# A change to a kernel

A Trainium2 kernel in raw Bass. Each change is traced through the code before it is run; then its result is given, and at the end why.

## The inputs

From the reference program:

~~~python
D_MODEL = 1024
BATCH = 1
SEQ = 512
DEPTH = 1
DEC_BATCH = 8
DEC_SEQ = 8
PAST_LEN = 4096
PAGE_SIZE = 128
BRANCH_W = 512
CHUNK = 128
GM_GROUPS = 8
GM_HD = BRANCH_W // GM_GROUPS
RW_HEADS = 8
RW_HD = BRANCH_W // RW_HEADS
RW_W_LORA = 64
RW_A_LORA = 64
RW_G_LORA = 128
RW_COLS = 3 * BRANCH_W + RW_W_LORA + RW_A_LORA + RW_G_LORA
XA_HEADS = 4
XA_HD = BRANCH_W // XA_HEADS
N_MEM = 256
N_BRANCH = 3
IN_COLS = 2 * BRANCH_W + RW_COLS + BRANCH_W + N_BRANCH * D_MODEL
IN_SPLITS = (BRANCH_W, 2 * BRANCH_W, 2 * BRANCH_W + RW_COLS, 3 * BRANCH_W + RW_COLS)
RW_SPLITS = (BRANCH_W, 2 * BRANCH_W, 3 * BRANCH_W, 3 * BRANCH_W + RW_W_LORA,
             3 * BRANCH_W + RW_W_LORA + RW_A_LORA)
N_GROUPS = 4
EXP_PER_GROUP = 8
EXP_TOPK = 2
EXP_FF = 512
RMS_EPS = 1e-6
LN_EPS = 1e-5
GN_EPS = 64e-5
kernel_name = "hybrid_gmlp_rwkv7_memxattn_hiermoe_step"
~~~

The reference program's inputs, by name, type and shape:

~~~text
x_prompt: float32 [1, 512, 1024]
x_sample: float32 [8, 8, 1024]
state_rwkv_S: float32 [1, 8, 8, 64, 64]
state_rwkv_shift: float32 [1, 8, 1792]
cache_mem_k: float32 [1, 8, 256, 4, 128]
cache_mem_v: float32 [1, 8, 256, 4, 128]
mem_prompt: float32 [1, 256, 1024]
norm1_g: float32 [1, 1024]
w_in: float32 [1, 1024, 6400]
gate_b: float32 [1, 3072]
gm_ln_g: float32 [1, 512]
gm_ln_b: float32 [1, 512]
gm_ws: float32 [1, 8, 128, 128]
gm_bs: float32 [1, 8, 128]
rw_mu: float32 [1, 1792]
rw_w0: float32 [1, 512]
rw_w2: float32 [1, 64, 512]
rw_a0: float32 [1, 512]
rw_a2: float32 [1, 64, 512]
rw_g2: float32 [1, 128, 512]
rw_k_k: float32 [1, 512]
rw_k_a: float32 [1, 512]
rw_r_k: float32 [1, 8, 64]
rw_lnx_g: float32 [1, 512]
rw_lnx_b: float32 [1, 512]
xa_wk: float32 [1, 1024, 512]
xa_wv: float32 [1, 1024, 512]
w_branch: float32 [1, 3, 512, 1024]
w_out: float32 [1, 1024, 1024]
norm2_g: float32 [1, 1024]
rg_w: float32 [1, 1024, 4]
rg_b: float32 [1, 4]
re_w: float32 [1, 4, 1024, 8]
re_b: float32 [1, 4, 8]
e_wg: float32 [1, 4, 8, 1024, 512]
e_wu: float32 [1, 4, 8, 1024, 512]
e_wd: float32 [1, 4, 8, 512, 1024]
final_g: float32 [1024]
~~~

## The kernel

This version passes the check below. Parts that the changes do not touch are left out, as marked.

~~~python
from contextlib import ExitStack
import concourse.bass as bass
import concourse.mybir as mybir
import numpy as np
from concourse.alu_op_type import AluOpType as ALU
ACT = mybir.ActivationFunctionType
AX = mybir.AxisListType
F32 = mybir.dt.float32
F32R = mybir.dt.float32r
I32 = mybir.dt.int32
U32 = mybir.dt.uint32
D = 1024
# ... lines 13 to 18 left out
NB = W // 128
TILES = [(128 * t, 128) for t in range(SEQ // 128)] + [(SEQ, NS)]
C = 64
# ... lines 22 to 47 left out
        self.sem, self.names, self.at, self.ahead = sem, list(names), {}, ahead
# ... lines 49 to 52 left out
    def done(self, instruction, name):
        assert self.names[self.next % len(self.names)] == name, (self.names[self.next % len(self.names)], name)
        self.next += 1
        instruction.then_inc(self.sem, 1)
    def wait(self, engine, name, i=0):
        value = i * len(self.names) + (self.ahead * len(self.names) + self.at[name])
        if isinstance(i, int):
            engine.wait_ge(self.sem, value)
        else:
            await_round(engine, self.sem, value)
# ... lines 63 to 66 left out
        self.engine, self.sem, self.base, self.n = engine, sem, 0, 0
        self.per, self.rounds = 0, 0
# ... lines 69 to 73 left out
        self.start, self.per = self.base + self.n, per
# ... lines 75 to 80 left out
    def add(kind, src, width, parts, tiles=KD):
# ... lines 82 to 103 left out
def build(nc, x_prompt, x_sample, state_rwkv_S, state_rwkv_shift, cache_mem_k, cache_mem_v, mem_prompt,
# ... lines 105 to 110 left out
    with ctx:
# ... lines 112 to 124 left out
        banks8 = ctx.enter_context(nc.psum_tensor("bank", [128, 8, 512], F32))
        psum = [banks8[:, b, :] for b in range(8)]
# ... lines 127 to 140 left out
        before = sb("before", [128, 128])
# ... lines 142 to 195 left out
        sx = [sb(f"sx{n}", [128, 4, NB, C], F32, at) for n, at in enumerate(set_at)]
# ... lines 197 to 364 left out
        UV_ORDER = [4, 0, 1, 2, 3]
        UV = [(k, t) for k in ("u", "v") for t in UV_ORDER]
        pe_u = Steps(sem("pe_u"), [(k, t) for k, t in UV if t != UV_ORDER[-1]])
        act_u = Steps(sem("act_u"), [x for k in ("u", "v") for x in [("part", k), (k, 0), (k, 4), (k, 1), (k, 2), (k, 3)]])
        dve_u = Steps(sem("dve_u"), ["u", "v"])
        TG = [(t, g) for t in range(5) for g in range(2)]
        pe_n1 = Steps(sem("pe_n1"), [("turned", *tg) for tg in TG] + ["par"])
        def both(name, t):
            return [(name, t, 0), (name, t, 1)]
        act_n1 = Steps(sem("act_n1"), ["table", ("sq", 0), ("root", 0), ("sq", 1), ("root", 1)] + both("hi", 0)
                       + [("sq", 2), ("root", 2)] + both("hi", 1) + [("sq", 3), ("root", 3)] + both("hi", 2) + [("sq", 4), ("root", 4)]
                       + both("hi", 3) + both("hi", 4) + ["par", "bs"])
        dve_n1 = Steps(sem("dve_n1"), ["clear", ("xn", 0), ("xn", 1)] + both("lo", 0) + [("xn", 2)] + both("lo", 1) + [("xn", 3)] + both("lo", 2)
                       + [("xn", 4)] + both("lo", 3) + both("lo", 4) + ["ok"])
        TURN_BANK = [0, 1, 2, 3, 4, 5, 6, 4, 5, 6]
        MIX = [12, 13, 4, 5, 6, 7, 0, 1, 2, 3, 8, 9, 10, 11]
        ROW0 = [12, 4, 6, 0, 2, 8, 10]
        unit_of_row = {ROW0[u] + m: (u, m) for u in range(RWKV_UNITS) for m in range(2)}
        ZA = [(w, b) for b in range(NB) for w in ("z", "a")]
        pe_r = Steps(sem("pe_r"), ["shift_in"] + ZA + ["heads"] + [("norm", b) for b in range(NB)]
                     + [f"shift_out{n}" for n in range(4)])
        act_r = Steps(sem("act_r"), [("t", 12), ("t", 13), "tanh", "gd"] + ZA[0:2] + [("t", 4), ("t", 5)] + ZA[2:6]
                      + [("sq", 0), ("sq", 1), ("t", 6), ("t", 7)] + ZA[6:8] + [("sq", 2), ("sq", 3), "root"]
                      + [("t", 0), ("t", 1)] + [("e1", b) for b in range(NB)] + [("t", 2), ("t", 3)] + [("m", b) for b in range(NB)]
                      + [("e3", b) for b in range(NB)] + [("t", b) for b in range(8, 12)] + [("row", n) for n in range(4)])
        dve_r = Steps(sem("dve_r"), ["prev"] + [("mixed", b) for b in MIX[0:6]] + [("sum", b) for b in range(NB)] + ["floor", "norm"]
                      + [("kkn", 0), ("b0", 0), ("kkn", 1), ("b0", 1), ("mixed", 0), ("kkn", 2), ("b0", 2), ("mixed", 1)]
                      + [("kkn", 3), ("b0", 3), ("mixed", 2), ("mixed", 3)] + [(w, b) for w in ("kf", "rk") for b in range(NB)]
                      + [("done", b) for b in range(NB)] + ["ends", "last"] + [("mixed", b) for b in range(8, 12)])
        pool_r = Steps(sem("pool_r"), [("last", b) for b in MIX])
        SMP = NC
        PAIRS = [(SMP, 0), (1, 2), (3, 4), (5, 6), (7,)]
        ROUNDS = len(PAIRS) + 1
        place_of = {c: (it, a) for it, pair_ in enumerate(PAIRS) for a, c in enumerate(pair_)}
        set_of = {c: 2 * (it % 2) + a for c, (it, a) in place_of.items()}
        levels_of = {c: 3 if c == SMP else 6 for c in place_of}
        lane = [[pair_[a] for pair_ in PAIRS if len(pair_) > a] for a in range(2)]
        def before_in_lane(c):
            it, a = place_of[c]
            return PAIRS[it - 1][a] if it else None
# ... lines 405 to 411 stand in the diff
        FIRST = [("x", SMP), ("x", 0), ("xturn", SMP), ("u", 0), ("u", SMP), ("y", 0), ("s", 0), ("y", SMP),
                 ("sn", 0), ("sn", 1), ("sn", 2), ("sn", 3)]
        STATE = FIRST + [x for c in range(1, NC) for x in [("x", c), ("u", c), ("y", c), ("s", c)]]
        pe_st = Steps(sem("pe_st"), [("s0", b) for b in range(NB)] + STATE + ["sfin"])
        act_st = Steps(sem("act_st"), [("s0", b) for b in range(NB)] + [x for x in STATE if x[0] != "s"] + ["sfin"])
        dve_st = Steps(sem("dve_st"), ["bw"] + [("spread", b) for b in range(NB)] + [("s", 0)]
                       + [("scale", b) for b in range(NB)] + [("s", c) for c in range(1, NC)])
        pe_gn = Steps(sem("pe_gn"), [("mean", 0), ("bonus", 0), ("var", 0), ("bonus", 1), ("scale", 0), ("g", 0),
                                     ("mean", 1), ("bonus", 2), ("mean", 2), ("var", 1), ("var", 2), ("g", 1),
                                     ("scale", 1), ("scale", 2), ("g", 2)])
        act_gn = Steps(sem("act_gn"), [("sq", 0), ("root", 0), ("affine", 0), ("sq", 1), ("sq", 2), "xsm", "roots",
                                       ("affine", 1), ("affine", 2)])
        dve_gn = Steps(sem("dve_gn"), [("centre", 0), ("bv", 0), ("var", 0), ("inverse", 0), ("bv", 1), ("unit", 0), ("add", 0), ("o", 0),
                                       ("centre", 1), ("bv", 2), ("centre", 2), "xsm", "vars", "inverses",
                                       ("unit", 1), ("unit", 2), ("add", 1), ("add", 2), ("o", 1), ("o", 2)])
        LATE = {1: slice(256, 448), 2: slice(448, NT)}
        pe_g = Steps(sem("pe_g"), ["w0", "w1", "ws"] + [("s", t) for t in range(5)] + [("turned", t) for t in range(5)])
        act_g = Steps(sem("act_g"), ["w0", "w1", "ws", "root"] + [("o", t) for t in range(5)])
        dve_g = Steps(sem("dve_g"), ["var"] + [("vn", t) for t in range(5)] + [("o", t) for t in range(5)])
        pool_g = Steps(sem("pool_g"), ["zero", "causal"])
        MG = [(m, g) for g in range(2) for m in range(2)]
        pe_q = Steps(sem("pe_q"), ["half0", "half1"])
        pe_x = Steps(sem("pe_x"), [("mem", *x) for x in MG] + ["kt0", "kt1"]
                     + [("score", 0), ("score", 1), ("score", 2), ("turned", 0), ("score", 3), ("turned", 1), ("o", 0), ("turned", 2),
                        ("o", 1), ("turned", 3), ("o", 2), ("skt", 0), ("o", 3)]
                     + [("skt", b) for b in range(1, DB)] + ["sscore", "sturned", "sback"])
        act_x = Steps(sem("act_x"), [("hi", *x) for x in MG] + ["kt0", "kt1", ("p", 0), ("p", 1)]
                      + [("turned", 0), ("p", 2), ("turned", 1), ("o", 0), ("p", 3), ("turned", 2), ("o", 1), ("turned", 3), ("o", 2),
                         ("skt", 0), ("o", 3)]
                      + [("skt", b) for b in range(1, DB)] + ["sp", "sturned", "sv", "so"])
        pe_v = Steps(sem("pe_v"), [("v", b) for b in range(DB)])
        dve_x = Steps(sem("dve_x"), [("lo", *x) for x in MG] + ["qm", ("max", 0), ("max", 1), ("p", 0), ("max", 2), ("turned", 0), ("p", 1), ("max", 3),
                                                                   ("turned", 1), ("p", 2), ("turned", 2), ("p", 3), ("turned", 3)]
                      + [("skt", b) for b in range(DB)] + ["smax", "sp", "sturned"])
        act_m = Steps(sem("act_m"), [("oh", n) for n in range(3)] + [("mh", d) for d in range(KD)])
        dve_m = Steps(sem("dve_m"), [("ol", n) for n in range(3)] + [("ml", d) for d in range(KD)])
        w_in_v = w_in[0].rearrange("(k p) n -> p k n", p=128)
        g2_loaded, wr_loaded, x2_stored, far_stored, listed = (sem(n) for n in ("g2_loaded", "wr_loaded", "x2_stored", "far_stored", "listed"))
        tab_loaded, fg_loaded = sem("tab_loaded"), sem("fg_loaded")
        eslot_loaded = [[sem(f"eslot{n}_half{f}_loaded") for f in range(2)] for n in range(NSLOT)]
# ... lines 452 to 484 left out
        def moe_sp(sp):
            def load(e, n, halves=(0, 1)):
                slot = (3 * e + n) % NSLOT
                for f in halves:
# ... lines 489 to 563 left out
        def out_act(act, c):
# ... lines 565 to 574 left out
            def turned(t):
# ... lines 576 to 581 left out
                act_o.done(act.activation(hT[:, t % 2, :, 0:tn], psum[1 + t % 2][:, :].rearrange("p (k n) -> p k n", n=128)[:, :, 0:tn],
                                          ACT.Copy), ("ht", c, t))
# ... lines 584 to 593 left out
        def out_dve(dve, c):
            cols = slice(512 * c, 512 * c + 512)
# ... lines 596 to 719 left out
        def moe_act(act, seq):
# ... lines 721 to 734 left out
            for i in range(2):
                act.activation(wsel[:, i, 0:SEQ], psum[6 - 2 * i][:, :], ACT.Copy)
            act_t.done(act.activation(wsel[:, :, SEQ:NT], psum[5][:, 0:2 * NS].rearrange("p (i n) -> p i n", i=2), ACT.Copy), "weights")
# ... lines 738 to 760 left out
        def moe_dve(dve, seq):
# ... lines 762 to 899 left out
            for t, (_, tn) in enumerate(TILES):
# ... lines 901 to 903 left out
                for c in range(2):
                    cols = slice(512 * c, 512 * c + 512)
# ... lines 906 to 985 left out
        def general_act(act):
            dve_e.wait(act, ("h", EX - 1))
            with act.If(some_overflow(act)):
                with act.Fori(0, EX) as e:
                    with act.Fori(0, MORE) as j:
# ... lines 991 to 994 left out
                        act_n.done(act.activation(ht[0][:, :, :], psum[3][:, 0:256].rearrange("p (f n) -> p f n", n=CAP), ACT.Copy), "ht")
# ... lines 996 to 1165 left out
        def _(pe):
            def unit(u, between=None, parts=(0, 1)):
# ... lines 1168 to 1174 left out
                if kind in ("rwkv", "q", "merge"):
                    def rows(tile0, wcols, nk, xh_, xl_, m):
                        for part, cols in ((pair(u, m)[:, 0, 0:256], slice(0, 256)), (pair(u, m)[:, 1, 0:320], slice(256, NT))):
# ... lines 1178 to 1285 left out
            PARTS = (slice(0, 256), slice(256, NT))
            def rwkv_part(u, m, n):
# ... lines 1288 to 1290 left out
                for k in range(KD):
                    w_ = slice(256 * k + 128 * m, 256 * k + 128 * m + 128)
# ... lines 1293 to 1368 left out
                    if t >= 0:
                        (dve_evac if t % 2 else act_evac).wait(pe, t // 2)
                    for n in range(2) if u else (1,):
                        mm = rwkv_part(u, m, n)
                        if m == 1 and n == 1:
                            mm.then_inc(unit_used, 1)
                        between(u, 2 * m + n)
            def each_head():
                for b in range(NB):
                    for p in (0, 64):
                        yield b, slice(p, p + 64)
            def head(bank, q, b):
                return psum[bank][q, 64 * b:64 * b + 64]
            def head2(bank, q, b):
                return psum[bank][q, 256 + 64 * b:320 + 64 * b]
            def lower(c):
                for b, q in each_head():
                    mm = pe.matmul(head2(4, q, b) if place_of[c][1] else head(4, q, b), ra[q, b, c, 1, :],
                                   bb[q, b, C * c:C * c + C], start=True, stop=True)
                pe_c[place_of[c][1]].done(mm, ("m", c))
            def upper(c, what, bank, lhs):
                for b, q in each_head():
                    mm = pe.matmul(psum[bank][q, :].rearrange("p (x b n) -> p b x n", x=2, n=C)[:, b], lhs(q, b), ra[q, b, c, :, :],
                                   start=True, stop=True)
                pe_c[place_of[c][1]].done(mm, (what, c))
            def scores(it):
                pair_ = PAIRS[it]
                if it == 0:
                    dve_r.wait(pe, "last")
                    act_evac.wait(pe, RWKV_UNITS - 1)
                    dve_evac.wait(pe, RWKV_UNITS - 1)
                elif it == 2:
                    act_st.wait(pe, ("sn", 0))
                else:
                    for a, c in enumerate(PAIRS[it - 1]):
                        dve_c[a].wait(pe, ("m", c))
                for c in pair_:
                    lower(c)
                for what in ("mt", "mk"):
# ... lines 1408 to 1414 stand in the diff
                            upper(c, "mt", 2 * a, lambda q, b: bb[q, b, C * c:C * c + C])
                        else:
                            upper(c, "mk", 2 * a + 1, lambda q, b: pt[q, NB + b, C * c:C * c + C])
            def level(c, n):
                a, t, last = place_of[c][1], sx[set_of[c]], levels_of[c] - 1
                if n == 0:
# ... lines 1421 to 1434 stand in the diff
                if c == SMP:
                    dve_st.wait(pe, "bw")
                    dve_r.wait(pe, ("mixed", 11))
                else:
                    act_turn.wait(pe, TURNS[n - 1])
                if c == 1:
                    act_turn.wait(pe, ("vb", 0))
                if c == 3:
                    act_st.wait(pe, ("sn", 1))
                for b, q in each_head():
                    pe.matmul(head(5, q, b), pt[q, 2 * NB + b, C * c:C * c + C], i64[q, :], start=True, stop=True)
                for b, q in each_head():
                    mm = pe.matmul(head2(5, q, b), bw[q, b, :] if c == SMP else bb[q, b, C * c:C * c + C], i64[q, :],
                                   start=True, stop=True)
                pe_turn.done(mm, ("vb", c))
            def turn_kt(it):
                act_turn.wait(pe, ("vb", PAIRS[it][0]))
                for a, c in enumerate(PAIRS[it]):
                    for b, q in each_head():
                        mm = pe.matmul((head2 if a else head)(5, q, b), kw[q, b, :] if c == SMP else pt[q, NB + b, C * c:C * c + C],
                                       i64[q, :], start=True, stop=True)
                pe_turn.done(mm, ("kt", it))
            def ready(c):
                act_turn.wait(pe, ("vb", c))
                dve_c[place_of[c][1]].wait(pe, ("level", c, levels_of[c] - 1))
            def x_of(c, bank):
                ready(c)
                if c > 0:
                    dve_st.wait(pe, ("s", c - 1))
                    act_st.wait(pe, ("sn", 2) if c == 1 else ("y", c - 1))
                for b, q in each_head():
                    mm = pe.matmul(head(bank, q, b), rkm[set_of[c]][q, 1, b, :], vb[set_of[c]][q, 0, b, :], start=True, stop=(c == 0))
                    if c > 0:
                        mm = pe.matmul(head(bank, q, b), ra[q, b, c, 1, :], st[q, b, :], start=False, stop=True)
                pe_st.done(mm, ("x", c))
            def u_of(c, bank, src):
                for b, q in each_head():
                    mm = pe.matmul(head(bank, q, b), sx[set_of[c]][q, 3, b, :], src[q, b, :], start=True, stop=True)
                pe_st.done(mm, ("u", c))
            def y_of(c, bank):
                n = set_of[c]
                for b, q in each_head():
                    pe.matmul(head(bank, q, b), vb[n][q, 0, b, :], rkm[n][q, 0, b, :], start=True, stop=False)
                    mm = pe.matmul(head(bank, q, b), ut[q, b, :], sx[n][q, 0, b, :], start=False, stop=(c == 0))
                    if c > 0:
                        mm = pe.matmul(head(bank, q, b), st[q, b, :], ra[q, b, c, 0, :], start=False, stop=True)
                pe_st.done(mm, ("y", c))
            def s_of(c, bank):
                act_turn.wait(pe, ("kt", place_of[c][0]))
                for b, q in each_head():
                    pe.matmul(head(bank, q, b), kt[set_of[c]][q, b, :], vb[set_of[c]][q, 0, b, :], start=True, stop=False)
                    mm = pe.matmul(head(bank, q, b), vb[set_of[c]][q, 1, b, :], ut[q, b, :], start=False, stop=True)
                pe_st.done(mm, ("s", c))
            def each_sample(bank, x, terms):
                for b in range(NB):
                    for n, (lhs, rhs) in enumerate(terms):
                        for p in (0, 64):
                            pe.matmul(head(bank, slice(p, p + 64), b), lhs[p:p + 64, b, :], rhs[p:p + 64, b, :], start=(n == 0),
# ... lines 1493 to 1499 left out
            def sample_x(bank):
                ready(SMP)
                act_st.wait(pe, ("s0", NB - 1))
                n = set_of[SMP]
                pe_st.done(each_sample(bank, 1, [(vb[n][:, 0], rkm[n][:, 1])]), ("x", SMP))
            def sample_turn(bank):
                for b, q in each_head():
                    mm = pe.matmul(head(bank, q, b), xs_c[q, b, :], i64[q, :], start=True, stop=True)
                pe_st.done(mm, ("xturn", SMP))
            def sample_y(bank):
                n = set_of[SMP]
                pe_st.done(each_sample(bank, 0, [(vb[n][:, 0], rkm[n][:, 0]), (us_t, sx[n][:, 0])]), ("y", SMP))
            def sample_s(b, bank):
                n = set_of[SMP]
# ... lines 1514 to 1566 left out
            for it in range(ROUNDS):
# ... lines 1568 to 1570 left out
                for n in range(6):
                    for c in pair_:
                        if n < levels_of[c]:
                            level(c, n)
# ... lines 1575 to 1592 left out
                    elif it == 1:
# ... lines 1594 to 1602 left out
                        elif n == 2:
# ... lines 1604 to 1607 left out
                            for a, c in enumerate(pair_):
                                dve_c[a].wait(pe, ("m", c))
# ... lines 1610 to 1638 left out
                    if it == 4:
                        if n == 0:
                            act_c[1].wait(pe, ("p", 6, 4))
                            dve_c[1].wait(pe, ("level", 6, 5))
# ... lines 1643 to 1654 left out
                        elif n == 3:
                            dve_c[0].wait(pe, ("m", NC - 1))
# ... lines 1657 to 1668 left out
                    if it == 5:
                        if n == 0:
                            act_c[0].wait(pe, ("p", 7, 4))
                            dve_c[0].wait(pe, ("level", 7, 5))
# ... lines 1673 to 1683 left out
            for b, q in each_head():
                mm = pe.matmul(head(6, q, b), st[q, b, :], i64[q, :], start=True, stop=True)
# ... lines 1686 to 1868 left out
        def heads3(ap):
            return ap.rearrange("p (h n) -> p h n", n=64)
        @block.scalar
        def _(act):
            seq = Sequence(act, act_seq)
            upto = split_plan()
            def split(u):
# ... lines 1876 to 1878 left out
                act.activation(unit_high(u), unit_raw(u), ACT.Copy).then_inc(hi_ready, 1)
# ... lines 1880 to 1887 left out
            def high(t):
                t0, tn = TILES[t]
                for g in range(2):
                    pe_n1.wait(act, ("turned", t, g))
                    act_n1.done(act.activation(xnh[:, 4 * g:4 * g + 4, t0:t0 + tn],
                                               psum[TURN_BANK[2 * t + g]][:, :].rearrange("p (k n) -> p k n", n=128)[:, :, 0:tn],
                                               ACT.Copy), ("hi", t, g))
# ... lines 1895 to 1906 left out
            act_n1.done(act.activation(par[:, 0:P_OK], psum[7][:, 0:P_OK], ACT.Copy), "par")
            act_n1.done(act.activation(bs_t[:, :], psum[7][:, 128:128 + GG], ACT.Copy), "bs")
            dve_n1.wait(act, "ok")
            def keep(b):
# ... lines 1911 to 1916 left out
                act.activation(mix[n % 2][:, 0:SEQ], pt[:, b, 1:SEQ + 1], ACT.Copy, scale=keep_)
                act_r.done(act.activation(mix[n % 2][:, SEQ:NT].rearrange("p (s t) -> p s t", t=DS), samples(b)[:, :, 1:DS + 1],
                                          ACT.Copy, scale=keep_), ("t", b))
# ... lines 1920 to 1928 left out
            for u in range(RWKV_UNITS):
                upto(min(u + 3, RWKV_UNITS), split)
                act.wait_ge(unit_used, u + 1)
                act.activation(two(pt[:, ROW0[u], 1:SEQ + 1]), rwkv_pair(u, 0)[:, :, 0:256], ACT.Copy)
                act_evac.done(act.activation(samples(ROW0[u])[:, :, 1:DS + 1],
                                             rwkv_pair(u, 0)[:, 1, 256:320].rearrange("p (s t) -> p s t", t=DS), ACT.Copy), u)
                keep(ROW0[u])
                keep(ROW0[u] + 1)
                if u == 0:
                    dve_r.wait(act, ("mixed", 12))
                    act_r.done(act.activation(pt[0:64, 12, 0:NT], pt[0:64, 12, 0:NT], ACT.Tanh), "tanh")
                    dve_r.wait(act, ("mixed", 13))
                    act_r.done(act.activation(pt[:, 13, 0:NT], pt[:, 13, 0:NT], ACT.Sigmoid), "gd")
                    for n in (0, 1):
                        decay_or_rate(n)
                elif u == 1:
                    for n in (2, 3, 4, 5):
                        decay_or_rate(n)
                    for b in (0, 1):
                        square(b)
                elif u == 2:
                    for n in (6, 7):
                        decay_or_rate(n)
                    for b in (2, 3):
                        square(b)
                    dve_r.wait(act, "floor")
                    act_r.done(act.activation(nrm[:, :, :], nrm[:, :, :], ACT.Sqrt), "root")
                elif u == 3:
                    pe_r.wait(act, "shift_in")
                    for b in range(NB):
                        dve_r.wait(act, ("sum", b))
                        act.activation(e1[:, b, 0:NC * (C + 1)].rearrange("p (c n) -> p c n", n=C + 1)[:, :, 1:C + 1],
                                       sig[b][:, 0:SEQ].rearrange("p (c n) -> p c n", n=C), ACT.Exp, scale=-DECAY)
                        act_r.done(act.activation(e1[:, b, NC * (C + 1):E1W].rearrange("p (c n) -> p c n", n=DS + 1)[:, :, 1:DS + 1],
                                                  sig[b][:, SEQ:NT].rearrange("p (c n) -> p c n", n=DS), ACT.Exp, scale=-DECAY), ("e1", b))
                elif u == 4:
                    for b in range(NB):
                        dve_r.wait(act, ("b0", b))
                        act_r.done(act.activation(aa[b][:, :], aa[b][:, :], ACT.Identity, bias=par[:, P_OK + b:P_OK + b + 1],
                                                  scale=par[:, P_KA + b:P_KA + b + 1]), ("m", b))
                    for b in range(NB):
                        act_r.wait(act, ("e1", b))
                        act_r.done(act.activation(sig[b][:, :], sig[b][:, :], ACT.Exp, scale=DECAY), ("e3", b))
            def halves(bank):
                return psum[bank][:, :].rearrange("p (x b n) -> p x b n", x=2, n=C)
# ... lines 1974 to 1986 stand in the diff
            def y_row(c):
                return o_rw[:, :, C * c:C * c + C]
            def sample_state(b, bank):
                pe_st.wait(act, ("sn", b))
                act_st.done(act.activation(sout[:, :, b, :], heads3(psum[bank][:, :]), ACT.Copy), ("sn", b))
            def turned_vb(c):
                pe_turn.wait(act, ("vb", c))
                act_turn.done(act.activation(vb[set_of[c]][:, :, :, :], halves(5), ACT.Copy), ("vb", c))
            def turned_kt(it):
                pe_turn.wait(act, ("kt", it))
                for a, c in enumerate(PAIRS[it]):
                    last = act.activation(kt[set_of[c]][:, :, :], halves(5)[:, a], ACT.Copy)
                act_turn.done(last, ("kt", it))
            for it in range(ROUNDS):
                pair_ = PAIRS[it] if it < len(PAIRS) else ()
                for n in range(6):
                    for c in pair_:
                        if n < levels_of[c] - 1:
                            power(c, n)
                    if pair_ and n == 0:
                        turned_vb(pair_[0])
                    if pair_ and n == 1:
                        turned_kt(it)
                    if n == 2 and len(pair_) > 1:
                        turned_vb(pair_[1])
                    if it == 0:
                        if n < NB:
                            pe_st.wait(act, ("s0", n))
                            act_st.done(act.activation(s0t[:, n, :, :], heads3(psum[6 + n % 2][:, :]), ACT.Copy), ("s0", n))
                        else:
                            for r in (2 * n - 8, 2 * n - 7):
                                pe_r.wait(act, f"shift_out{r}")
                                w_ = min(512, RW - 512 * r)
                                act_r.done(act.activation(sho[:, 512 * r:512 * r + w_], psum[6 + r % 2][0:9, 0:w_], ACT.Copy), ("row", r))
                    elif it == 1:
                        if n == 0:
                            state(xs_c[:, :, :], 6, ("x", SMP))
                            state(xt[:, :, :], 7, ("x", 0))
                        elif n == 1:
                            state(xs_t[:, :, :], 6, ("xturn", SMP))
# ... lines 2027 to 2067 left out
            act_gn.done(act.activation(xsm[:, :, 0:NS], xnh[:, :, SEQ:NT].bitcast(F32), ACT.Copy), "xsm")
# ... lines 2069 to 2071 left out
            act_st.done(act.activation(sfin[:, :, :], heads3(psum[6][:, 0:256]), ACT.Copy), "sfin")
# ... lines 2073 to 2078 left out
            for kind, dst in (("u", ug), ("v", vg)):
# ... lines 2080 to 2085 left out
                act_u.done(act.activation(dst[0:NS, 4, :], psum[bank_of[4]][64:64 + NS, :], ACT.Copy), ("part", kind))
# ... lines 2087 to 2097 left out
            for n in range(2):
                pe_g.wait(act, f"w{n}")
                act_g.done(act.activation(wt[:, 4 * n:4 * n + 4, :], psum[n][:, :].rearrange("p (g n) -> p g n", n=128),
                                          ACT.Copy), f"w{n}")
            pe_g.wait(act, "ws")
            act_g.done(act.activation(wst[:, :, :], psum[2][0:NS, :].rearrange("p (g n) -> p g n", n=NS), ACT.Copy), "ws")
            dve_g.wait(act, "var")
            act_g.done(act.activation(mv[:, :, 1], mv[:, :, 1], ACT.Sqrt), "root")
            for u in range(first_unit["q"], first_unit["q"] + 2):
# ... lines 2107 to 2109 left out
                act.activation(two(qt[:, 2 * n, 0:SEQ]), prompt_of(u, 0), ACT.Copy)
                act_evac.done(act.activation(qt[:, 2 * n, SEQ:NT], sample_of(u, 0), ACT.Copy), u)
            act.wait_ge(stored, 16 * (4 + NB))
            for n, (m, g) in enumerate(MG):
                pe_x.wait(act, ("mem", m, g))
                act_x.done(act.activation(mth[:, 4 * g:4 * g + 4, 128 * m:128 * m + 128],
                                          psum[n][:, :].rearrange("p (k n) -> p k n", n=128), ACT.Copy), ("hi", m, g))
            for t, (t0, tn) in enumerate(TILES):
                pe_g.wait(act, ("turned", t))
                act_g.done(act.activation(o_gm[:, :, t0:t0 + tn],
                                          psum[5 + t % 3][:, :].rearrange("p (b n) -> p b n", n=128)[:, :, 0:tn], ACT.Copy), ("o", t))
            upto(first_unit["wv"] + 2, split)
            act.wait_ge(unit_used, first_unit["wk"] + 2)
            act_evac.done(act.activation(kn[:, :, :], banks8[:, WIDE_BANK["wk"][0]:WIDE_BANK["wk"][0] + 2, :], ACT.Copy),
                          first_unit["wk"] + 1)
            upto(first_unit["merge"] + 1, split)
            for m in range(2):
                pe_x.wait(act, f"kt{m}")
                act_x.done(act.activation(ktm[:, :, 128 * m:128 * m + 128],
                                          psum[6 + m][:, :].rearrange("p (x n) -> p x n", n=128), ACT.Copy), f"kt{m}")
# ... lines 2130 to 2135 left out
            def half_turned(t):
                pe_x.wait(act, ("turned", t))
                act_x.done(act.activation(prts[t % 2][:, 0:4, :], psum[2][:, :].rearrange("p (n t) -> p n t", t=128), ACT.Copy),
                           ("turned", t))
            def attended(t):
                pe_x.wait(act, ("o", t))
                act_x.done(act.activation(o_xa[:, :, 128 * t:128 * t + 128],
                                          psum[4 + t % 2][:, :].rearrange("p (x t) -> p x t", t=128), ACT.Copy), ("o", t))
            def half_keys(b):
                pe_x.wait(act, ("skt", b))
                act_x.done(act.activation(ktms[b % 2][:, 0:2, :], psum[SKT_BANK[b % 2]][:, :].rearrange("p (x n) -> p x n", n=NM), ACT.Copy),
# ... lines 2147 to 2150 left out
            act_evac.done(act.activation(vn[:, :, :], banks8[:, WIDE_BANK["wv"][0]:WIDE_BANK["wv"][0] + 2, :], ACT.Copy),
# ... lines 2152 to 2168 left out
            for m in range(2):
                last = act.activation(own_rows(m, 0), turned_rows(m, 0), ACT.Copy)
# ... lines 2171 to 2173 left out
            act_x.done(act.activation(prob[:, 0, :], psum[6][:, 0:256], ACT.Copy), "sv")
            pe_x.wait(act, "sback")
            act_x.done(act.activation(o_xa[:, :, SEQ:NT], psum[2][:, 0:XH * NS].rearrange("p (x t) -> p x t", t=NS),
                                      ACT.Copy), "so")
            act_x.wait(act, "so")
            for n, o in enumerate((o_gm, o_rw, o_xa)):
                act_m.done(act.activation(oh[:, NB * n:NB * n + NB, :], o[:, :, :], ACT.Copy), ("oh", n))
            for u in range(first_unit["merge"], first_unit["out"]):
# ... lines 2182 to 2192 left out
                if b == 2:
                    dve_evac.wait(act, u)
                    act_m.done(act.activation(mh[:, d, :], mt[:, d, :], ACT.Copy), ("mh", d))
# ... lines 2196 to 2200 left out
        def _(dve):
# ... lines 2202 to 2283 left out
                    dve_r.done(dve.tensor_tensor(bb[:, b, :], bb[:, b, :], sig[b][:, :], ALU.mult), ("done", b))
# ... lines 2285 to 2317 left out
                    unit_rows(2)
                    mixed(1)
                elif u == 4:
                    unit_rows(3)
                    mixed(2)
                    mixed(3)
                    for b in range(NB):
                        act_r.wait(dve, ("m", b))
                        dve_r.done(dve.tensor_tensor(pt[:, NB + b, 0:NT], pt[:, NB + b, 0:NT], aa[b][:, :], ALU.mult), ("kf", b))
                    for b in range(NB):
                        dve_r.wait(dve, ("kf", b))
                        dve_r.done(dve.scalar_tensor_tensor(row9(pt[:, b, 0:NT]), ra[:, b, :, 0, :], par[:, P_RK + b:P_RK + b + 1],
                                                            row9(pt[:, NB + b, 0:NT]), ALU.mult, ALU.mult), ("rk", b))
                elif u == 5:
                    decayed()
                elif u == 6:
                    mixed(8)
                    mixed(9)
            def four(ap):
                return ap.unsqueeze(1).to_broadcast([128, NB, C])
            def over_i(ap):
                return ap.unsqueeze(2).to_broadcast([128, NB, C])
            def halves(bank):
                return psum[bank][:, :].rearrange("p (x b n) -> p x b n", x=2, n=C)
            def masks(pair_):
                def m_of(c):
                    return 1 if c == SMP else 0
                def up_of(c):
                    return up[:, m_of(c), :, :].unsqueeze(2).to_broadcast([128, 2, NB, C])
                for a, c in enumerate(pair_):
                    for b_, c_ in enumerate(pair_):
                        pe_c[b_].wait(dve, ("m", c_))
                    dve_c[a].done(dve.tensor_tensor(sx[set_of[c]][:, 2, :, :], halves(4)[:, a], four(low_s[:, m_of(c), :]), ALU.mult), ("m", c))
                for a, c in enumerate(pair_):
                    pe_c[a].wait(dve, ("mt", c))
                    dve_c[a].done(dve.tensor_tensor(sx[set_of[c]][:, 0:2, :, :], halves(2 * a), up_of(c), ALU.mult), ("mt", c))
                for a, c in enumerate(pair_):
                    dve_c[a].wait(dve, ("mt", c))
                    dve_c[a].done(dve.tensor_tensor(sx[set_of[c]][:, 3, :, :], sx[set_of[c]][:, 1, :, :], four(i64[:, :]), ALU.add), ("x0", c))
                for a, c in enumerate(pair_):
# ... lines 2358 to 2367 stand in the diff
                if c == 0:
                    dve_st.done(dve.tensor_tensor(st[:, :, :], heads3(psum[bank][:, 0:256]), end, ALU.mult), ("s", c))
                else:
                    dve_st.wait(dve, ("s", c - 1))
                    seq(dve.tensor_tensor(st[:, :, :], st[:, :, :], heads3(psum[bank][:, 0:256]), ALU.add))
                    dve_st.done(dve.tensor_tensor(st[:, :, :], st[:, :, :], end, ALU.mult), ("s", c))
            own_ = own[:, :].unsqueeze(2).to_broadcast([128, DB, HD])
            def spread(b):
                act_turn.wait(dve, ("kt", 0))
                dve.tensor_tensor(bsp[:, b, :, :], vb[set_of[SMP]][:, 1, b, :].unsqueeze(1).to_broadcast([128, DB, HD]), own_, ALU.mult)
                dve_st.done(dve.tensor_tensor(ksp[:, b, :, :], kt[set_of[SMP]][:, b, :].unsqueeze(1).to_broadcast([128, DB, HD]),
                                              own_, ALU.mult), ("spread", b))
            seq(dve.memset(gnr[1][:, 0:2, :], 1.0))
            g0_banks = banks8[:, 2:4, :].rearrange("p x (b n) -> p x b n", n=256)
            def g0_rows(ap):
                return ap.rearrange("p (x b) n -> p x b n", b=2)
            def late_banks(part, bank):
                if part == 1:
                    return banks8[:, bank:bank + 2, 0:384].rearrange("p x (b n) -> p x b n", n=192)
                return psum[bank][:, :].rearrange("p (b n) -> p b n", n=128)
            def late_rows(part, ap):
                return g0_rows(ap) if part == 1 else ap
            def values(part):
                return late_rows(part, pt[:, 2 * NB:3 * NB, LATE[part]])
            o_late = {part: late_rows(part, o_rw[:, :, LATE[part]]) for part in (1, 2)}
            for it in range(ROUNDS):
                pair_ = PAIRS[it] if it < len(PAIRS) else ()
                masks(pair_)
                if it == 0:
                    mixed(10)
# ... lines 2398 to 2404 stand in the diff
                            spread(n - 2)
                    elif it == 1:
                        if n == 2:
                            state(0, 4)
                        elif n == 3:
                            pe_st.wait(dve, ("y", SMP))
                            act_st.wait(dve, ("s0", NB - 1))
                            for b in range(NB):
                                dve_st.done(dve.tensor_tensor(s0t[:, b, :, :], s0t[:, b, :, :],
                                                              wcs[:, b, :].unsqueeze(2).to_broadcast([128, DB, HD]), ALU.mult), ("scale", b))
                    else:
                        prev = PAIRS[it - 1]
                        if n % 3 == 2 and n // 3 < len(prev):
                            state(prev[n // 3], 7)
                    o0 = g0_rows(o_rw[:, :, 0:256])
                    if it == 4:
                        if n == 0:
                            pe_gn.wait(dve, ("mean", 0))
                            dve_gn.done(dve.tensor_tensor(o0, o0, g0_banks, ALU.subtract), ("centre", 0))
                        elif n == 1:
                            pe_gn.wait(dve, ("bonus", 0))
                            dve_gn.done(dve.tensor_tensor(g0_rows(gbv[0]), g0_banks, g0_rows(pt[:, 2 * NB:3 * NB, 0:256]), ALU.mult), ("bv", 0))
                        elif n == 2:
                            pe_gn.wait(dve, ("var", 0))
                            dve_gn.done(dve.tensor_scalar(gnr[0][:, :, :], psum[2][:, 0:16].rearrange("p (t h) -> p t h", h=8), GN_EPS, None, ALU.add),
                                        ("var", 0))
                        elif n == 3:
                            act_gn.wait(dve, ("root", 0))
                            dve_gn.done(dve.reciprocal(gnr[0][:, :, :], gnr[0][:, :, :]), ("inverse", 0))
                        elif n == 4:
                            pe_gn.wait(dve, ("bonus", 1))
                            dve_gn.done(dve.tensor_tensor(late_rows(1, gbv[1][:, :, :]), late_banks(1, 4), values(1), ALU.mult), ("bv", 1))
                            pe_gn.wait(dve, ("scale", 0))
                            dve_gn.done(dve.tensor_tensor(o0, o0, g0_banks, ALU.mult), ("unit", 0))
                        elif n == 5:
                            act_gn.wait(dve, ("affine", 0))
                            dve_gn.done(dve.tensor_tensor(o0, o0, g0_rows(gbv[0]), ALU.add), ("add", 0))
                            pe_gn.wait(dve, ("g", 0))
                            dve_gn.wait(dve, ("add", 0))
                            dve_gn.done(dve.tensor_tensor(o0, o0, g0_banks, ALU.mult), ("o", 0))
# ... lines 2445 to 2466 left out
                dve_gn.done(dve.tensor_tensor(o_late[part], o_late[part], late_rows(part, gbv[part][:, :, :]), ALU.add), ("add", part))
# ... lines 2468 to 2496 left out
            def gated(t):
# ... lines 2498 to 2502 left out
                seq(dve.tensor_tensor(heads3(gtmp[0:tn, :]), heads3(psum[4 + t % 4][0:tn, :]), bias, ALU.add))
# ... lines 2504 to 2511 left out
            for n, (m, g) in enumerate(MG):
                act_x.wait(dve, ("hi", m, g))
                cut = (slice(None), slice(4 * g, 4 * g + 4), slice(128 * m, 128 * m + 128))
# ... lines 2515 to 2642 left out
                pool_r.done(pool.tensor_copy(ends_p[:, b, :], pt[:, b, SEQ:585:9]), ("last", b))
# ... lines 2644 to 2678 left out
~~~

## The check

Each version is built for the chip and then run in the instruction-level simulator with its race detector on. The run must end, and the outputs must be finite and agree with the reference within bounds. A version can fail by a data race, a semaphore race, a deadlock, NaN or inf, wrong values, a read of memory that it has not written, or a refusal by the build. The simulator fills memory that was never written with NaN and refuses most reads of bytes that still belong to an earlier tile.

## Change 1, to the kernel above

~~~diff
--- before.py
+++ after.py
@@ -405,7 +405,7 @@
         pe_c = [Steps(sem(f"pe_c{a}"), [x for c in lane[a] for x in [("m", c), ("mt", c), ("mk", c)]
                                         + [("level", c, n) for n in range(levels_of[c])]]) for a in range(2)]
         dve_c = [Steps(sem(f"dve_c{a}"), [x for c in lane[a] for x in [("m", c), ("mt", c), ("x0", c), ("mk", c)]
-                                          + [("level", c, n) for n in range(1, levels_of[c])]]) for a in range(2)]
+                                          + [("level", c, n) for n in range(levels_of[c])]]) for a in range(2)]
         act_c = [Steps(sem(f"act_c{a}"), [("p", c, n) for c in lane[a] for n in range(levels_of[c] - 1)]) for a in range(2)]
         TURNS = [x for it, pair_ in enumerate(PAIRS) for x in [("vb", pair_[0]), ("kt", it)] + [("vb", c) for c in pair_[1:]]]
         pe_turn, act_turn = Steps(sem("pe_turn"), TURNS), Steps(sem("act_turn"), TURNS)
@@ -1408,7 +1408,7 @@
                     for a, c in enumerate(pair_):
                         o = before_in_lane(c)
                         if o is not None and what == "mt":
-                            act_c[a].wait(pe, ("p", o, levels_of[o] - 2))
+                            dve_c[a].wait(pe, ("level", o, levels_of[o] - 2))
                         if o is not None and what == "mk":
                             dve_c[a].wait(pe, ("level", o, levels_of[o] - 1))
                         if what == "mt":
@@ -1421,14 +1421,23 @@
                     dve_c[a].wait(pe, ("mt", c))
                 else:
                     act_c[a].wait(pe, ("p", c, n - 1))
-                    dve_c[a].wait(pe, ("mk", c) if n == 1 else ("level", c, n - 1))
-                for b, q in each_head():
-                    if n < last:
-                        mm = pe.matmul(head2(2 * a, q, b), t[q, 1, b, :], t[q, 2, b, :], start=True, stop=True)
-                    if n < last - 1:
-                        mm = pe.matmul(head(2 * a, q, b), t[q, 2, b, :], t[q, 1, b, :], start=True, stop=True)
-                    if n > 0:
-                        mm = pe.matmul(head(2 * a + 1, q, b), t[q, 2, b, :], t[q, 3, b, :], start=True, stop=True)
+                    dve_c[a].wait(pe, ("level", c, n - 1))
+                for b in range(NB):
+                    for p in (0, 64):
+                        q = slice(p, p + 64)
+                        if n == last:
+                            mm = pe.matmul(head(2 * a + 1, q, b), t[q, 2, b, :], t[q, 3, b, :], start=True, stop=True)
+                        elif n == last - 1:
+                            mm = pe.matmul(head2(2 * a, q, b), t[q, 2, b, :], t[q, 3, b, :], start=True, stop=True)
+                        elif n == 0:
+                            mm = pe.matmul(head(2 * a, q, b), t[q, 2, b, :], t[q, 1, b, :], start=True, stop=True)
+                        else:
+                            mm = pe.matmul(psum[2 * a][q, :].rearrange("p (x b n) -> p b x n", x=2, n=C)[:, b], t[q, 2, b, :],
+                                           t[q, 1:4:2, b, :], start=True, stop=True)
+                    for p in (0, 64):
+                        q, other = slice(p, p + 64), slice(64 - p, 128 - p)
+                        if n < last:
+                            mm = pe.matmul(head(2 * a + 1, other, b), t[q, 1, b, :], t[q, 2, b, :], start=True, stop=True)
                 pe_c[a].done(mm, ("level", c, n))
             def turn_vb(c):
                 n = TURNS.index(("vb", c))
@@ -1974,13 +1983,8 @@
             def power(c, n):
                 a, t = place_of[c][1], sx[set_of[c]]
                 pe_c[a].wait(act, ("level", c, n))
-                if n == 0:
-                    dve_c[a].wait(act, ("x0", c))
-                if n < levels_of[c] - 2:
-                    last = act.activation(t[:, 1:3, :, :], halves(2 * a), ACT.Copy)
-                else:
-                    last = act.activation(t[:, 2, :, :], halves(2 * a)[:, 1], ACT.Copy)
-                act_c[a].done(last, ("p", c, n))
+                act.activation(t[0:64, 2, :, :], heads3(psum[2 * a + 1][64:128, 0:256]), ACT.Copy)
+                act_c[a].done(act.activation(t[64:128, 2, :, :], heads3(psum[2 * a + 1][0:64, 0:256]), ACT.Copy), ("p", c, n))
             def state(dst, bank, name):
                 pe_st.wait(act, name)
                 act_st.done(act.activation(dst, heads3(psum[bank][:, 0:256]), ACT.Copy), name)
@@ -2358,10 +2362,15 @@
                     pe_c[a].wait(dve, ("mk", c))
                     dve_c[a].done(dve.tensor_tensor(rkm[set_of[c]][:, :, :, :], halves(2 * a + 1), up_of(c), ALU.mult), ("mk", c))
             def grown(c, n):
-                a, x = place_of[c][1], sx[set_of[c]][:, 3, :, :]
+                a, t, last = place_of[c][1], sx[set_of[c]], levels_of[c] - 1
                 pe_c[a].wait(dve, ("level", c, n))
-                dve_c[a].wait(dve, ("mk", c) if n == 1 else ("level", c, n - 1))
-                dve_c[a].done(dve.tensor_tensor(x, x, heads3(psum[2 * a + 1][:, 0:256]), ALU.add), ("level", c, n))
+                if n < last - 1:
+                    done = dve.tensor_copy(t[:, 1, :, :], halves(2 * a)[:, 0])
+                if n > 0:
+                    dve_c[a].wait(dve, ("level", c, n - 1))
+                    grown_by = halves(2 * a + 1)[:, 0] if n == last else halves(2 * a)[:, 1]
+                    done = dve.tensor_tensor(t[:, 3, :, :], t[:, 3, :, :], grown_by, ALU.add)
+                dve_c[a].done(done, ("level", c, n))
             def state(c, bank):
                 pe_st.wait(dve, ("s", c))
                 end = over_i(wcp[:, :, c])
@@ -2398,7 +2407,7 @@
                     mixed(11)
                 for n in range(6):
                     for c in pair_:
-                        if 1 <= n < levels_of[c]:
+                        if n < levels_of[c]:
                             grown(c, n)
                     if it == 0:
                         if n >= 2:
~~~

### Trace

1. The hunks in order.
 - `dve_c` gains `("level", c, 0)` per chunk, directly after `("mk", c)`.
 - `scores`, "mt" branch: the wait on `act_c ("p", o, levels-2)` becomes `dve_c ("level", o, levels-2)`.
 - `level`: for n > 0 the DVE wait is always `("level", c, n-1)`. Matmuls are regrouped: banks 2a and 2a+1, with a new cross product into `head(2 * a + 1, other, b)` for every n < last.
 - `power`: the ACT copy now takes bank 2a+1 with the partition halves swapped, into `t[:, 2]`. The `x0` wait is gone.
 - `grown`: DVE copies bank 2a half 0 to `t[:, 1]` and adds bank 2a half 1 (or bank 2a+1 at last) into `t[:, 3]`.
 - DVE loop: `grown` is now also called at n = 0.

2. Do the step lists agree with the `done` calls? For chunk 0, levels_of is 6 and last is 5. `masks` posts m, mt, x0, mk, and `grown` then posts levels 0 to 5, matching the new list of ten names. In `grown`, n = 0 has `n < last - 1`, so `done` is bound by the copy. For n = 1 to 3 both instructions run, and for n = 4 and 5 only the add. For SMP last is 2: n = 0 copies, while n = 1 and 2 add. `done` is always bound. `act_c` keeps n = 0 to 4 (0 and 1 for SMP) and is posted once per call, so the counts agree.

3. Are the new matmul shapes legal? At n = 1 for chunk 0 the moving operand `t[q, 1:4:2, b, :]` is [64, 2, 64], and the output `psum[2a][q].rearrange(...)[:, b]` is [64, 2, 64] with 128 columns. The output stays within one bank. The cross product has lhs and rhs on partitions q and its output on `other`, starting at 0 or 64. The row position comes from the operands and the column position from the output, which the Trainium skill's TensorE page describes, so a tile such as (0, 64) is fine.

4. Do two row tiles meet in one bank and quadrant? Main products go from rows q to bank 2a, partitions q. Cross products go from rows q to bank 2a+1, partitions `other`. Within a level each bank × quadrant gets a single row tile. At last, bank 2a+1 is written from rows q onto q, after `act_c ("p", c, last-1)`, which depends on the earlier cross products having completed. That closes it inside the level sequence. The boundary from "mk" to level 0 remains and is taken in step 6.

5. Is the power data right? For n = 0 the product `t2.T @ t1` goes to bank 2a half 0 and becomes the new `t1`. The cross product `t1.T @ t2` on swapped partitions becomes the new `t2`, and `power` swaps it back: `t[0:64, 2]` from partitions 64:128, and the reverse. Each operand's partitions come from dim 0, and ACT reading PSUM into SBUF is allowed. At n = last-1 only half 1 is used (`t2.T @ t3`), and `grown` reads `halves(2 * a)[:, 1]` there. At last it reads bank 2a+1 half 0, which was written by `head(2 * a + 1, q, b)`. The algebra is consistent.

6. Is bank 2a+1 free at level 0? That bank first holds the "mk" scores: `upper(c, "mk", 2 * a + 1, ...)` fills all 512 columns on all partitions. DVE evacuates them with `rkm[set_of[c]] = halves(2 * a + 1) * up_of(c)`, posted as `("mk", c)`. The old level 0 wrote bank 2a only, and bank 2a+1 was first touched at n = 1 behind the old wait `("mk", c) if n == 1`. Now level 0 executes `pe.matmul(head(2 * a + 1, other, b), t[q, 1, b, :], t[q, 2, b, :], ...)` because 0 < last. Its only wait is `dve_c[a].wait(pe, ("mt", c))`.

7. The first trip by hand: it = 0, pair (SMP, 0).
 - For a = 0 the `dve_c[0]` steps are m, mt, x0, mk, so PE's wait for mt is met two increments before mk.
 - DVE issues m(SMP), m(0), mt(SMP), mt(0), x0(SMP), x0(0), mk(SMP), mk(0).
 - PE has already queued both "mt" and both "mk" score groups. Once mt(SMP) posts, PE can start level(SMP, 0) and write bank 1, columns 0 to 255.
 - DVE still has mt(0), x0(SMP) and x0(0) ahead of mk(SMP), whose read of bank 1 comes after them. For a = 1, bank 3 meets the same: level(0, 0) needs only mt(0), while mk(0) is the last of DVE's list.

8. Does something else order PE's write after that read? Reaching `("mk", c)` on DVE needs `pe_c ("mk", c)`, which PE posts at the end of the score group, so it orders only the read after the scores. `("level", c, 0)` on `pe_c` is waited by `grown`, after mk in DVE order, which is the wrong direction. The wait `dve_c ("level", c, n-1)` acts from n = 1, too late. Lines 1568 to 1570 before the n loop are left out. They cannot be checked, but the printed `scores` holds no wait on mk of its own chunk, and the removed n == 1 clause was the printed mk guard ahead of the levels.

9. Correction to step 4: the boundary case is a plain unordered pair, PE write against DVE read of the same bank and quadrants. The skill's PSUM page says such an overlap of two engines on one bank × quadrant is a collision that hardware does not arbitrate. If PE runs clear ahead, `rkm` gets level 0 products instead of scores, so the values would be wrong as well.

10. The remaining places.
 - `scores` "mt" into bank 2a: its last reader is DVE's add at last-1, that is levels_of - 2, the waited name. "mk" into bank 2a+1 waits for the last level. Both close.
 - `power` without x0: it writes only `t[:, 2]`, whose readers in level n have completed by `pe_c`. `t[:, 1]` is now rewritten by DVE.
 - `grown` n = 0 writes `t[:, 1]` after `pe_c ("level", c, 0)`, so PE's reads are done.
 - Later PE users of banks 2 and 3 at it = 4 wait on `("p", 6, 4)` and `("level", 6, 5)`, both still posted.

11. Weighing: no wait cycle shows, since level 0 needs less than before. The fault is the level 0 cross product into bank 2a+1, unordered with DVE's mk evacuation, on every pair from the first round. A race detector should report it before any output comparison; wrong `rkm` values rank second. The forecast is a data race.

Verdict before the run: it fails with a data race (chance of passing: 4 in 100).

### Result

The version failed with a data race.

~~~text
PsumBankConflict: PSUM bank conflict (core 0): PE WRITE(bank) and the earlier PE WRITE(bank) both use PSUM bank 1, partitions 64-95, and nothing orders them: the earlier instruction is PE instruction #919 and engine PE is only synchronized with PE instructions through #903. PSUM collision: two Tensor Engine matmuls from different row tiles (stationary operands at SBUF partitions 64 and 0, tiling mode 64x64) write the same PSUM bank quadrant (partitions 64-127 and 64-127) without ordering. The PE array runs different row tiles of one tiling mode concurrently; on trn2 this is NRT error 1004 (PSUM_COLLISION) at 4 or more fp32 columns per matmul and silently wrong sums at 1-2 columns.
Prior Instruction I-1810 :  PE Matmult out=[dt.float32@bank_set+262848:[[4096, 64], [256, 2], [1, 64]]] in=[dt.float32@ra_79_set+299392:[[4608, 64], [1, 128]], dt.float32@pt_77_set+528767:[[8190, 64], [1, 64]]] start_tensor_calc=True stop_tensor_calc=True tile_size=(64, 64) tile_position=(64, 64)  update:S[pe_c0]++1
Current Instruction I-1822 :  PE Matmult out=[dt.float32@bank_set+262656:[[4096, 64], [1, 64]]] in=[dt.float32@sx0_106_set+512:[[1024, 64], [1, 64]], dt.float32@sx0_106_set+256:[[1024, 64], [1, 64]]] start_tensor_calc=True stop_tensor_calc=True tile_size=(64, 64) tile_position=(0, 64) 
~~~

## Trying a fix

The message pairs two PE writes to bank 1. The earlier one, #919, carries the `pe_c0` increment: it closes `upper(SMP, "mk", 1, ...)`, from rows 64 to partitions 64-127. The current one is the first cross product of `level(SMP, 0)`, from rows 0 to the same partitions. Its wait, `("mt", c)`, reaches only #903, the end of SMP's "mt" group: eight "mt" matmuls of chunk 0 and eight "mk" of SMP lie between. Step 6 found the missing guard, but step 9 named only DVE's read. The changed `head(2 * a + 1, other, b)` line, active at n = 0, set it off. Level 0 must wait for `dve_c ("mk", c)`, which follows PE's scores and also covers DVE's read; a `pe_c` wait would miss that read. Both lanes use this line.

~~~diff
--- before.py
+++ after.py
@@ -1419,5 +1419,5 @@
                 a, t, last = place_of[c][1], sx[set_of[c]], levels_of[c] - 1
                 if n == 0:
-                    dve_c[a].wait(pe, ("mt", c))
+                    dve_c[a].wait(pe, ("mk", c))
                 else:
                     act_c[a].wait(pe, ("p", c, n - 1))
~~~

DVE posts "mk" only after PE's own "mk" group and after reading bank 2a+1, so both pairs on that bank are ordered, in both lanes. It also follows "mt" and "x0", covering the rewrite of `t[:, 1]`. No cycle shows: `masks` precedes every `grown` and needs only scores queued before the levels. Later row-tile switches are ordered by `("p", c, last - 1)` and the last level. Left-out users of banks 0 to 3 remain the main risk. Chance of passing: 88 in 100.

The patched version passed the check.

The patched version differs from the failing one in that wait alone, so the run bears out that the wait removes the reported conflict. That it also orders DVE's read of bank 2a+1 follows from the code. The patched version was not run on a chip. The patch cures the fault and keeps the change. It gives up one overlap: level 0's products into bank 2a, which need only "mt", now wait too. By reading, issuing them first, with the wait ahead of the cross products, would keep it; that was not run.

## Why change 1 failed

The rule comes from the Trainium skill's PSUM page: matmuls of different row tiles of one tiling mode may not write one PSUM bank quadrant unordered. Before the change level 0 wrote only bank 2a, from rows q onto q, and bank 2a+1 came at n = 1 behind `("mk", c) if n == 1`, also from rows q onto q. The page measured error 1004 for such writes on trn2, so a run on the chip could end with that error.

The trace in hindsight. Steps 6 and 7 decided it: level 0 enters bank 2a+1 behind only the mt wait. The partner named was not the reported one. Step 9, "the boundary case is a plain unordered pair, PE write against DVE read", is false as a full account, since PE also collides with PE. Step 4 deferred this boundary, and step 6 did not test the row tiles there. Step 11 repeats the error when it says the fault is the cross product "unordered with DVE's mk evacuation". Its "level 0 needs less than before" is false too: the change left level 0's wait as it was.

The DVE read pair is nevertheless real in the failing code, by reading; the run did not report it. The patched version closes it with the same wait. Step 8 set aside unseen lines; the message settles that none orders the pair of PE writes. None orders the read pair either, since DVE's read waits for those scores and a wait on it would have ordered the writes as well.

To carry over. Check this as well as the engines that read the bank.
